# A change to a kernel

A Trainium2 kernel in raw Bass. Each change is traced through the code before it is run; then its result is given, and at the end why.

## The inputs

From the reference program:

~~~python
D_MODEL = 1024
BATCH = 1
SEQ = 512
DEPTH = 1
CHUNK = 64
CONV_CH = D_MODEL
CONV_WIDTH = 31
SG_WIDTH = D_MODEL
SG_HEADS = 8
SG_HEAD_DIM = SG_WIDTH // SG_HEADS
SG_BLOCK = 128
N_GROUPS = 4
EXPERTS_PER_GROUP = 8
N_EXPERTS = N_GROUPS * EXPERTS_PER_GROUP
TOP_K = 2
D_EXPERT = D_MODEL // 2
EXPERT_BLOCK = 256
IN_COLS = 2 * CONV_CH + 2 * SG_WIDTH + 2 * D_MODEL
EPS = 1e-6
N_HEADS_A = 8
HEAD_DIM_A = 64
N_IDX_HEADS = 16
IDX_DIM = 64
TOPK_MAX = 256
N_HEADS_B = 8
QK_NOPE_DIM = 64
QK_ROPE_DIM = 32
V_DIM_B = 64
Q_LORA = 384
KV_LORA = 256
D_MIX = N_HEADS_A * HEAD_DIM_A + N_HEADS_B * V_DIM_B
D_FF = 2816
ROPE_THETA = 10000.0
Q_BLOCK = 128
PROJ_SIZES = (
    N_HEADS_A * HEAD_DIM_A,
    HEAD_DIM_A,
    HEAD_DIM_A,
    N_IDX_HEADS * IDX_DIM,
    IDX_DIM,
    N_IDX_HEADS,
    Q_LORA,
    KV_LORA,
    QK_ROPE_DIM,
)
D_PROJ = sum(PROJ_SIZES)
_drawn_inputs = setup_inputs
def setup_inputs(seed=0):
    out = dict(first_inputs(seed))
    for name, value in second_inputs(seed + 1).items():
        if name != "x":
            out[name + "_2"] = value
    return out
def setup_inputs(seed=0):
    import zlib
    import numpy as np
    out = dict(_drawn_inputs(seed))
    spreads = {}
    factors = {'conv_ln_g': 2.897,
     'sg_ln_g': 3.708,
     'sg_ln_b': 3.307,
     'b_sg': 4.55,
     'b_router_group': 3.818,
     'b_router_expert': 4.312,
     'g_q_lat_2': 5.801,
     'g_kv_lat_2': 3.269,
     'g_ffn2_2': 3.158}
    for name, (base, spread) in spreads.items():
        noise = np.random.default_rng([zlib.crc32(name.encode()), seed]).standard_normal(out[name].shape)
        drawn = base * np.exp(spread * noise) if base else spread * noise
        out[name] = __import__('jax').numpy.asarray(drawn.astype(out[name].dtype))
    for name, factor in factors.items():
        out[name] = (out[name] * factor).astype(out[name].dtype)
    return out
~~~

## The kernel

This version passes the check below. Parts that the changes do not touch are left out, as marked.

~~~python
from contextlib import ExitStack
import numpy as np
import concourse.bass as bass
from concourse import mybir
P = 128
T = 512
TT = T // P
D = 1024
KT = D // P
EPS = 1e-6
CONV_W = 31
PAD = CONV_W - 1
HEADS_SG = 8
DVE_CONV = 6
N_OWN = D // P - DVE_CONV
SG_CHUNK = 64
GROUPS, PER_GROUP = 4, 8
EXPERTS = GROUPS * PER_GROUP
D_EXP = 512
TOP = 2
CAP, CAP_BITS = 64, 6
PASSES = (TOP * T) // CAP + EXPERTS
FF = 2816
FT = FF // P
HALF = D // 2
HALF_T = T // 2
BIG = 1.0e5
NEG = -1.0e30
FAR = -3.0e38
MARK = -3.3e38
AWAY = 99.0
HA, HDA, HI, HB = 8, 64, 16, 8
NOPE, ROPE, VB = 64, 32, 64
QL, KVL = 384, 256
C_QA, C_KA, C_VA, C_QI = 0, 512, 576, 640
C_KI, C_WI, C_CQ, C_CKV, C_KR = 1664, 1728, 1744, 2128, 2384
NARROW = 384
TOPK = 128
RAW, SPLIT = 4, 2
WSLOTS = 3
CK, CN = 2, 512
F32 = mybir.dt.float32
F32R = mybir.dt.float32r
I32 = mybir.dt.int32
ALU = mybir.AluOpType
ACT = mybir.ActivationFunctionType
AX = mybir.AxisListType
C_IN, G_IN, N_IN = 0, 0, 12
C_SGO, G_SGO = 48, 12
C_CVO, G_CVO = 56, 14
C_WO, G_WO = 64, 16
C_UP = [72, 186]
G_UP = [18, 38]
N_UP = 11
C_DN = [116, 230]
G_DN = [29, 49]
C_MIX, G_MIX, N_MIX = 158, 31, 5
C_MO, G_MO = 178, 36
PRODUCTS = ("A11B11", "S3T3", "A12B21", "S2T2", "A22T4", "S1T1", "S4B22")
QUARTERS = {0: (0, 0), 2: (1, 0), 6: (1, 1)}
# ... lines 61 to 67 stand in the diff
K_CB = 640
K_IOTA = 1152
K_TOK = 1216
K_HALF = 1220
K_CA = 1224
K_SA, K_CBT, K_SB = K_CA + T, K_CA + 2 * T, K_CA + 3 * T
K_N = K_CA + 4 * T
K_Q = K_N
K_I2 = K_Q + P + 2 * T
K_ALL = K_I2 + T
def constants():
    c = np.zeros((P, K_ALL), np.float32)
    p = np.arange(P)
    c[:, K_ID:K_ID + P] = np.eye(P)
    c[:, K_ONE:K_ONE + P] = 1
    c[:, K_UP:K_UP + P] = p[:, None] < p[None, :]
    def rotation(starts, half):
        m = np.zeros((P, P), np.float32)
        for s in starts:
            for j in range(half):
                m[s + half + j, s + j] = -1
                m[s + j, s + half + j] = 1
        return m
    c[:, K_RA:K_RA + P] = rotation((0, HDA), HDA // 2)
    c[:, K_RB:K_RB + P] = rotation((NOPE,), ROPE // 2)
    c[:, K_CB + 384:K_CB + 512] = np.where(p[None, :] <= p[:, None], 0, NEG)
    c[:, K_IOTA:K_IOTA + 64] = np.arange(64)
    c[:, K_TOK:K_TOK + TT] = p[:, None] + P * np.arange(TT)
    c[:, K_HALF] = p // CAP
    def angles(dim):
        inv = np.float32(10000.0) ** (-np.arange(0, dim, 2, dtype=np.float32) / np.float32(dim))
        return np.arange(T, dtype=np.float32)[None, :] * inv.astype(np.float32)[:, None]
    a = angles(HDA)[p % (HDA // 2)]
    c[:, K_CA:K_CA + T], c[:, K_SA:K_SA + T] = np.cos(a), np.sin(a)
    b = angles(ROPE)[p % (ROPE // 2)]
    rope = ((p >= NOPE) & (p < NOPE + ROPE))[:, None]
    c[:, K_CBT:K_CBT + T] = np.where(rope, np.cos(b), 1)
    c[:, K_SB:K_SB + T] = np.where(rope, np.sin(b), 0)
    c[:, K_Q:K_Q + P] = rotation(range(0, P, ROPE), ROPE // 2)
    c[:, K_Q + P:K_Q + P + T], c[:, K_Q + P + T:K_I2] = np.cos(b), np.sin(b)
    c[:, K_I2:K_ALL] = 2 * np.arange(T)
    return c
def program(nc, A, out):
    with ExitStack() as ctx:
        def sb(name, n, dt=F32):
            return ctx.enter_context(nc.sbuf_tensor(name, [P, n], dt))
        def sem(name):
            return ctx.enter_context(nc.semaphore(name))
        NR = GROUPS + EXPERTS
        const = sb("const", K_N)
        vec = sb("vec", 432)
        wr_ = sb("w_router", KT * NR + NR)
        scatter_row = sb("scatter_row", PASSES + 4, I32)
        sched = sb("schedule", 2 * PASSES + 3 + EXPERTS, I32)
        e_int = sb("expert_of_pass", 2 * PASSES, I32)
        mix_gain = sb("mix_gain", 8)
        g_cur = [sb(f"gather_now{b}", 1, I32) for b in range(2)]
        s_cur = [sb(f"scatter_now{b}", 1, I32) for b in range(2)]
        pos_i = sb("slot_of_token", TT * TOP, I32)
        row_gain = sb("gathered_row_gain", 8)
        gather_row = sb("gather_row", PASSES + 4, I32)
        eps_t = sb("eps", 3)
        sb("up_to_a_boundary", 5)
        xT_ = sb("xT", KT * T)
        raw_ = sb("w_raw", RAW * CK * CN)
        with nc.sbuf_tensor("expert_down_third", [P, 2 * SPLIT * CK * CN], F32) as wd3_:
            pass
        whi_ = sb("w_hi", SPLIT * CK * CN, F32R)
        wlo_ = sb("w_lo", SPLIT * CK * CN, F32R)
        stat_mean = sb("stat_mean", T)
        stat_std = sb("stat_std", T)
        eps_col = eps_t[:, 0:1]
        sq_ = sb("sq", 2 * T)
        junk = sb("unused_squares", T)
        def tiles(t, n=T):
            return t[:, :].rearrange("p (k n) -> p k n", n=n)
        xT, sq = tiles(xT_), tiles(sq_)
        raw = raw_[:, :].rearrange("p (s k n) -> p s k n", s=RAW, k=CK)
        whi = whi_[:, :].rearrange("p (s k n) -> p s k n", s=SPLIT, k=CK)
        wlo = wlo_[:, :].rearrange("p (s k n) -> p s k n", s=SPLIT, k=CK)
# ... lines 148 to 172 left out
        with ExitStack() as c1:
# ... lines 174 to 178 left out
            with ExitStack() as c2:
                act_ = c2.enter_context(nc.sbuf_tensor("products", [P, FT * T], F32))
                s2_ = c2.enter_context(nc.sbuf_tensor("token_sums_2", [P, N_UP * HALF_T], F32))
                s4_ = c2.enter_context(nc.sbuf_tensor("token_sums_4", [P, N_UP * HALF_T], F32))
                dx_ = c2.enter_context(nc.sbuf_tensor("down_operands", [P, DSLOTS * 4 * HALF_T], F32R))
                s1_ = c2.enter_context(nc.sbuf_tensor("token_sums_1", [P, N_UP * HALF_T], F32))
# ... lines 185 to 202 left out
        dxh, dxl = (dx_[:, :].rearrange("p (s f k n) -> p s f k n", s=DSLOTS, f=2, k=CK)[:, :, f] for f in range(2))
# ... lines 204 to 251 left out
        w_lo = sem("w_lo_ready")
        w_used = sem("w_used")
# ... lines 254 to 301 left out
        def square(eng, src, gain=1.0):
            if cnt["sq_act"] >= 2:
                eng.wait_ge(sq_u, cnt["sq_act"] - 1)
            eng.activation(sq[:, cnt["sq_act"] % 2, :], src, ACT.Square, scale=gain).then_inc(sq_r, 1)
            cnt["sq_act"] += 1
        def squares(eng, src, tile_wait, n=KT, gain=None):
            for k in range(n):
                tile_wait(k)
                square(eng, src[:, k, :], 1.0 if gain is None else gain[:, k:k + 1])
# ... lines 311 to 328 left out
        def rows_ready(eng, stage, half, t):
            if stage % 2 and half and t != 1:
                eng.wait_ge(x1_r, rows_before(stage, 1) + (1 if t else 2))
            elif stage % 2 or t == TT - 1:
# ... lines 333 to 335 left out
        def turn_half(eng, bt, half, ready=None, ts=range(TT)):
            for t in ts:
                if ready is not None:
# ... lines 339 to 352 left out
        def square_row(eng, out, src, total):
            eng.wait_ge(rsq_r, cnt["rsq"])
            eng.activation(out, src, ACT.Square, accum_out=total).then_inc(rsq_r, 1)
# ... lines 356 to 395 left out
        def load_chunk(eng, c, slot, src, second=None, n2=0):
            if not isinstance(c, int) or c >= RAW:
                eng.wait_ge(w_lo, c - RAW + 1)
            if second is None:
                eng.dma_start(raw[:, slot, :, :], src).then_inc(w_raw[slot], 16)
            else:
                eng.dma_start(raw[:, slot, :, 0:CN // 2], src).then_inc(w_raw[slot], 16)
                eng.dma_start(raw[:, slot, :, CN // 2:CN], second).then_inc(w_raw2[slot], 16)
        def split_hi(eng, c0, k, i=0, step=0, up=None, n=CN):
            slot = (c0 + k) % RAW
            eng.wait_ge(w_raw[slot], 16 * ((c0 + k) // RAW + 1) + i * (16 * step // RAW))
            if up is not None:
                eng.wait_ge(w_raw2[slot], 16 * (up // RAW + 1) + i * (16 * step // RAW))
            if step or c0 + k >= SPLIT:
                eng.wait_ge(w_used, c0 + k - SPLIT + 1 + i * step)
            eng.activation(whi[:, (c0 + k) % SPLIT, :, 0:n], raw[:, slot, :, 0:n], ACT.Copy).then_inc(w_hi, 1)
        def split_lo(eng, c0, k, i=0, step=0, n=CN):
            slot, s = (c0 + k) % RAW, (c0 + k) % SPLIT
            eng.wait_ge(w_hi, c0 + k + 1 + i * step)
            eng.tensor_tensor(wlo[:, s, :, 0:n], raw[:, slot, :, 0:n], whi[:, s, :, 0:n].bitcast(F32),
                              ALU.subtract).then_inc(w_lo, 1)
# ... lines 417 to 420 left out
        def mul_chunk(eng, c0, k, g, kts, xh, xl, first, last, i=0, step=0, ms=range(4)):
            s = (c0 + k) % SPLIT
            eng.wait_ge(w_lo, c0 + k + 1 + i * step)
# ... lines 424 to 428 left out
            mm.then_inc(w_used, 1)
        def mul_group(eng, c0, g, xh, xl, i=0, step=0):
            if step or g >= 2:
                eng.wait_ge(evac[g % 2], seen(g) - 1 + i * (step // 8))
            for k in range(4):
                mul_chunk(eng, c0, k, g, (2 * k, 2 * k + 1), xh, xl, k == 0, k == 3, i, step)
        def mul_groups(eng, c0, g0, n, xh, xl):
# ... lines 436 to 439 left out
            if pairs - lo > 1:
                with eng.Fori(lo, pairs) as i:
# ... lines 442 to 456 left out
        def stat(o, t=None):
            return small[:, o:o + TT] if t is None else small[:, o + t:o + t + 1]
        def row(name, n):
            src = A[name]
            src = src.rearrange("o h q -> o (h q)") if len(src.shape) == 3 else src
            return src.to_broadcast([P, n])
        def x1_ready(eng, half, t):
            rows_ready(eng, 0, half, t)
        def sp_vectors(sp):
            for name, (o, n) in at.items():
                src = A[name]
                src = src.rearrange("(k p) -> k p", p=P) if len(src.shape) == 1 else \
                    src.rearrange("o (k p) -> (o k) p", p=P)
                sp.dma_start(vec_rows[o % P:o % P + n, o // P, :], src).then_inc(vec_in, 16)
# ... lines 471 to 530 left out
        def mul_rows(eng, c, g, kts, xh, xl, first, last):
            s = c % SPLIT
            eng.wait_ge(w_lo, c + 1)
# ... lines 534 to 542 left out
            mm.then_inc(w_used, 1)
        def pe_block1(pe):
# ... lines 545 to 577 left out
            def turn_rows(src, t):
                b = (4, 6, 0, 2)[t]
                for k in range(KT):
                    mm = pe.transpose(psum[:, b + k // 4, (k % 4) * P:(k % 4 + 1) * P], src[:, k, t * P:(t + 1) * P], ident)
# ... lines 582 to 611 left out
            def first_chunk():
                s = C_IN % SPLIT
                pe.wait_ge(w_lo, C_IN + 1)
# ... lines 615 to 619 left out
                mm.then_inc(w_used, 1)
# ... lines 621 to 691 left out
        def act_block1(act):
            def read_group(g):
                act.wait_ge(w_used, C_IN + 4 * g + 4)
# ... lines 695 to 721 left out
            def square_rows(src, i, mean, sum_):
# ... lines 723 to 725 left out
                act.activation(row_squares, src[:, t, :], ACT.Square, bias=stat(mean, t), accum_out=stat(sum_, t)).then_inc(
# ... lines 727 to 823 left out
        def dve_block1(dve):
# ... lines 825 to 845 left out
            def read_glu(g):
                dve.wait_ge(w_used, C_IN + 4 * g + 4)
# ... lines 848 to 853 left out
            done = [0]
            def convolve(n):
                for i in range(done[0], min(done[0] + n, KT * (CONV_W - 1))):
# ... lines 857 to 866 left out
                done[0] += n
# ... lines 868 to 895 left out
            def read_gated(g, name, gate_):
                dve.wait_ge(w_used, 4 * g + 4)
# ... lines 898 to 972 left out
        def residual_rows(dve, stage, half, used, scale=None, ts=range(TT)):
            g = ROWS_G[stage] + half
            for t in ts:
                if t < TT - 1:
                    dve.wait_ge(row_done, (TT - 1) * (stage + half) + stage // 2 + t + 1)
                else:
                    dve.wait_ge(w_used, used)
                rows = rows_tok[:, t, half * HALF:half * HALF + HALF]
                if scale is None:
# ... lines 982 to 986 left out
        moe = {n: sem("moe_" + n) for n in (
            "h_tok", "h_dram", "routed", "table",
            "tables", "x_t", "x", "gu", "act", "prod", "h_t", "h", "y", "pass", "done", "begun", "sums", "drained", "pair", "prepared", "hot", "spread", "gu_half")}
# ... lines 990 to 1036 left out
        def expert_rows(name, e, k):
            src = A[name].rearrange("o e (h p k) n -> (o e) p h k n", p=P, k=k)
            return src[e] if isinstance(e, int) else src[bass.ds(e, 1)].rearrange("o p h k n -> p (o h) k n")
        def load_gate_up(sp, e, b, hs=(0, 1)):
            for h in hs:
                landed = (w_gu, w_gu2)[h]
                for w, name in enumerate(("w_expert_gate", "w_expert_up")):
                    src = A[name].rearrange("o e (h p k) n -> (o e) h p k n", p=P, k=KT // 2)
                    src = src[e, h] if isinstance(e, int) else src[bass.ds(e, 1), h].rearrange("o p k n -> p (o k) n")
                    sp.dma_start(wgu[b][:, w, h * KT // 2:(h + 1) * KT // 2, :], src).then_inc(landed[b], 16)
# ... lines 1047 to 1057 left out
        def sp_moe(sp):
            sp.wait_ge(w_used, C_WO)
# ... lines 1060 to 1064 left out
            sp.wait_ge(w_used, C_WO + 8)
# ... lines 1066 to 1074 left out
            def end_of(i, b):
                o = S_END + WSLOTS * i + b
                place = sched[0:1, o:o + 1] if isinstance(i, int) else sched[0:1, bass.ds(o, 1)]
# ... lines 1078 to 1088 left out
            with sp.Fori(1, EXPERTS // WSLOTS) as i:
# ... lines 1090 to 1095 left out
            sp.wait_ge(moe["done"], 1)
# ... lines 1097 to 1103 left out
        def logits_part(pe, k):
            if k < 4:
                pe.wait_ge(xt_a, k + 1)
            elif k % 2 == 0:
# ... lines 1108 to 1116 left out
        def pe_moe(pe):
# ... lines 1118 to 1141 left out
            def turn(n, b):
                pe.wait_ge(gathered[b], 16 * (n // 2 + 1) if isinstance(n, int) else n * 8 + (16 - 8 * b))
                if not isinstance(n, int) or n >= 2:
# ... lines 1145 to 1148 left out
            def gate_up(n, b, w, halfway, turns):
                for k in range(KT):
                    if k == KT // 2:
                        if halfway is not None:
# ... lines 1153 to 1161 left out
            def down(n, b, w):
# ... lines 1163 to 1168 left out
            def turns_of(n):
                return pe.value_load(sched[0:1, n:n + 1] if isinstance(n, int) else sched[0:1, bass.ds(S_TURN + n, 1)],
                                     min_val=0, max_val=EXPERTS // WSLOTS)
            def slot_of(n):
                return pe.value_load(sched[0:1, S_SLOT + n:S_SLOT + n + 1] if isinstance(n, int)
# ... lines 1174 to 1193 left out
            def second_half(n, b):
                turns, slot = turns_of(n), slot_of(n)
                def down_of(w):
                    pe.wait_ge(w_dn[w], turns * 16 + 16)
                    down(n, b, w)
                pe.wait_ge(moe["h"], n + 1)
                if not isinstance(n, int) or n >= 2:
# ... lines 1201 to 1214 left out
            pe.sem_inc(moe["pass"], 1)
# ... lines 1216 to 1225 left out
            with pe.Fori(1, PASSES // 2) as i:
# ... lines 1227 to 1250 left out
        def act_moe(act):
# ... lines 1252 to 1267 left out
            def pass2(n, b):
                act.wait_ge(moe["gu"], n + 2)
                if not isinstance(n, int) or n >= 2:
# ... lines 1271 to 1279 left out
            with act.Fori(1, PASSES // 2) as i:
# ... lines 1281 to 1293 left out
        def dve_moe(dve):
            dve.wait_ge(tables_in, 48)
            dve.tensor_tensor(both_gains, gain_of("norm_final_g"), gain_of("g_ffn1_2"), ALU.mult).then_inc(gain_r, 1)
            dve.wait_ge(w_lo, C_WO + 8)
# ... lines 1298 to 1416 left out
            def weighted(n, b):
                dve.wait_ge(moe["pass"], n + 2)
                if not isinstance(n, int) or n >= 2:
                    dve.wait_ge(scattered[b], (n - b) * 8)
                w = row_weight[:, n:n + 1] if isinstance(n, int) else row_weight[:, bass.ds(n, 1)]
# ... lines 1422 to 1433 left out
            with dve.Fori(1, PASSES // 2) as i:
# ... lines 1435 to 1437 left out
            n = last_pair(dve)
            h_in(n, 0)
            product(n + 1, 1)
            dve.sem_inc(moe["drained"], 1)
            for t in range(TT):
                sum_rows(dve, t)
        def sum_rows(dve, t):
            dve.wait_ge(y_in[t], 16)
            dve.tensor_tensor(rows_tok[:, t, :], y_tok[:, t, 0, :], rows_tok[:, t, :], ALU.add).then_inc(moe["pair"], 1)
            dve.wait_ge(moe["pair"], 2 * t + 1)
            dve.tensor_tensor(rows_tok[:, t, :], y_tok[:, t, 1, :], rows_tok[:, t, :], ALU.add).then_inc(moe["pair"], 1)
        def sum_last(dve, t):
            dve.wait_ge(moe["spread"], t + 1)
            dve.wait_ge(moe["pair"], 2 * t + 2)
            b = (4 + 2 * t) % 8
            if t < TT - 1:
                dve.tensor_tensor(rows_tok[:, t, :], psum[:, b:b + 2, :].rearrange("p b n -> p (b n)"), rows_tok[:, t, :],
                                  ALU.add).then_inc(moe["sums"], 1)
                return
            for q in range(2):
                cols = slice(q * T, q * T + T)
                dve.tensor_tensor(rows_tok[:, t, cols], psum[:, b + q, :], rows_tok[:, t, cols], ALU.add).then_inc(
                    moe["sums"], 1)
        def pool_moe(pool):
            pool.wait_ge(lg_u, KT)
            pool.memset(ar1[:, 24576:25600], 0.0).then_inc(idx_r, 1)
            pool.wait_ge(moe["tables"], 1)
            pool.wait_ge(moe["h_dram"], 16 * TT)
            def gather(n, b):
                if not isinstance(n, int) or n >= 2:
                    pool.wait_ge(moe["x_t"], n - 1)
                if isinstance(n, int) and n < 2:
                    now = gather_row[:, n:n + 1]
                    pool.sem_inc(idx_r, 1)
                else:
                    g = gather_row[:, n:n + 1] if isinstance(n, int) else gather_row[:, bass.ds(n, 1)]
                    now = g_cur[b][:, 0:1]
                    pool.tensor_copy(g_cur[b][:, :], g).then_inc(idx_r, 1)
                    pool.wait_ge(idx_r, 4 if isinstance(n, int) and n == 2 else 2 * n - 1)
                pool.sem_inc(moe["begun"], 1)
                pool.indirect_dma_start(xg[b], None, h_dram[:, :], bass.IndirectOffsetOnAxis(ap=now, axis=0),
                                        bounds_check=2 * T - 1, oob_is_err=False).then_inc(gathered[b], 16)
            def scatter(n, b):
                s = scatter_row[:, n:n + 1] if isinstance(n, int) else scatter_row[:, bass.ds(n, 1)]
                if not isinstance(n, int) or n >= 2:
                    pool.wait_ge(scattered[b], (n - b) * 8)
                pool.tensor_copy(s_cur[b][:, :], s).then_inc(idx_r, 1)
                pool.wait_ge(idx_r, 2 * n + 6)
                pool.wait_ge(moe["y"], n + 1)
                pool.sem_inc(moe["begun"], 1)
                pool.indirect_dma_start(y_dram[:, :], bass.IndirectOffsetOnAxis(ap=s_cur[b][:, 0:1], axis=0), y_row[b], None,
                                        bounds_check=2 * TOP * T - 1, oob_is_err=False).then_inc(scattered[b], 16)
            pool.wait_ge(moe["prepared"], 64)
            pool.wait_ge(idx_r, 1)
            gather(0, 0)
            gather(1, 1)
            gather(2, 0)
            pool.wait_ge(moe["tables"], 2)
            def two(i):
                for b in range(2):
                    gather(2 * i + 3 + b, 1 - b)
                    scatter(2 * i + b, b)
            two(0)
            total = pool.value_load(sched[0:1, S_END + EXPERTS - 1:S_END + EXPERTS], min_val=EXPERTS, max_val=PASSES)
            with pool.Fori(1, PASSES // 2) as i:
                with pool.If(i * 2 + 2 < total):
                    two(i)
            n = last_pair(pool)
            for b in range(2):
                pool.wait_ge(scattered[b], n * 8)
                pool.wait_ge(gathered[b], n * 8 + (32 - 16 * b))
            pool.sem_inc(moe["done"], 1)
            pool.wait_ge(moe["prepared"], 80)
            for b in range(2):
                pool.tensor_copy(token_col[:, b:b + 1], gather_row[:, bass.ds(n + b, 1)]).then_inc(idx_r, 1)
                pool.wait_ge(idx_r, 2 * n + 5 + 2 * b)
                pool.sem_inc(moe["begun"], 1)
                pool.tensor_scalar(hot_of[b], junk[:, :], const[:, K_HALF:K_HALF + 1], token_col[:, b:b + 1], ALU.add,
                                   ALU.is_equal).then_inc(idx_r, 1)
            pool.wait_ge(idx_r, 2 * n + 8)
# ... lines 1518 to 1524 stand in the diff
        dx_lo = sem("down_operand_lo_ready")
        first_kept = sem("down_first_product_kept")
        joined = sem("down_sums_joined")
        fscaled_r = sem("ffn_gate_scaled")
        fprod_r = sem("ffn_products_scaled")
        diag = ar3[:, 24576:25088]
        kept = sq_[:, :].rearrange("p (t n) -> p t n", t=2)
        row_junk = ar3[:, 8192:9216]
        over_root = stat_std[:, :].unsqueeze(1).to_broadcast([P, 2, T])
        def pair_size(m):
            return min(CK, N_UP - CK * m)
        def down_weights(j):
            return A[f"w{j + 1}_down_2"].rearrange("o (k e p) n -> p e (o k) n", e=2, p=P)
        def weight_quarter(down, m, e, half):
            return down[:, e, CK * m:CK * m + pair_size(m), half * CN:half * CN + CN]
        def term(j, n, m):
            return terms[j][n][:, CK * m:CK * m + pair_size(m), :]
        def weights_of(down, j, prod, m):
            if prod in QUARTERS:
                return weight_quarter(down, m, *QUARTERS[prod])
            return term(j, TERM_OF[prod], m)
        def raw_of_down(j, x):
            return raw[:, (C_DN[j] + x) % RAW, 0:pair_size(x % N_CH), :]
        def operand_of(x):
            prod, m = x // N_CH, x % N_CH
            ks, first, second = slice(CK * m, CK * m + pair_size(m)), slice(0, HALF_T), slice(HALF_T, T)
            return (act[:, ks, 0, first], act[:, ks, 0, second], act[:, ks, 1, first], s2[:, ks, :],
                    act[:, ks, 1, second], s1[:, ks, :], s4[:, ks, :])[prod]
        def down_slots(x):
            s, n = x % DSLOTS, pair_size(x % N_CH)
            third = hlo_[:, 4 * T:8 * T].rearrange("p (f k n) -> p f k n", f=2, k=CK)
            high, low = (whi[:, s], wlo[:, s]) if s < SPLIT else (third[:, 0], third[:, 1])
            return high[:, 0:n, :], low[:, 0:n, :], dxh[:, s, 0:n, :], dxl[:, s, 0:n, :]
        def sp_ffn(sp, j):
            gate = A[f"w{j + 1}_gate_2"].rearrange("o (k p) n -> p (o k) n", p=P)
            up = A[f"w{j + 1}_up_2"].rearrange("o (k p) n -> p (o k) n", p=P)
            down = A[f"w{j + 1}_down_2"].rearrange("o (k p) n -> p (o k) n", p=P)
            H = CN // 2
            def load_group(g, i=0, ks=range(4)):
                c = (g + 2 * i) * H
                cols = slice(c, c + H) if isinstance(c, int) else bass.ds(c, H)
                for k in ks:
                    load_chunk(sp, C_UP[j] + 4 * g + k + 8 * i, (C_UP[j] + k) % RAW, gate[:, 2 * k:2 * k + 2, cols],
                               up[:, 2 * k:2 * k + 2, cols])
            if j == 0:
                sp.wait_ge(moe["drained"], 1)
                load_group(0, ks=(0,))
                sp.wait_ge(moe["spread"], 1)
                load_group(0, ks=(1,))
                sp.wait_ge(moe["spread"], TT)
                load_group(0, ks=(2, 3))
                load_group(1)
            with sp.Fori(1 - j, N_UP // 2) as i:
                for g in range(2):
# ... lines 1579 to 1585 stand in the diff
                sp.dma_start(raw[:, (C_DN[j] + x) % RAW, 0:pair_size(m), :], weights_of(down, j, prod, m)).then_inc(
                    w_raw[(C_DN[j] + x) % RAW], 16)
            if j:
                sp.wait_ge(joined, 16)
# ... lines 1590 to 1614 stand in the diff
                k = g + 2 * i
                k = slice(k, k + 1) if isinstance(k, int) else bass.ds(k, 1)
                n = N_SUM_OPS * j + 4 * g + 8 * i
                a11, a12 = act[:, k, 0, 0:HALF_T], act[:, k, 1, 0:HALF_T]
                a21, a22 = act[:, k, 0, HALF_T:T], act[:, k, 1, HALF_T:T]
                pool.tensor_tensor(a21, a11, a21, ALU.subtract).then_inc(sums_r, 1)
                pool.wait_ge(sums_r, n + 1)
                pool.tensor_tensor(s2[:, k, :], a22, a21, ALU.add).then_inc(sums_r, 1)
                pool.wait_ge(sums_r, n + 2)
# ... lines 1624 to 1635 stand in the diff
                turn_half(pe, 4, 0, lambda t: pe.wait_ge(moe["sums"], max(t + 1, 2)))
                hold_clock(pe, 0, 2)
                def second_halves(t):
                    pe.wait_ge(lo_r, 4 * KT + 4)
                    pe.wait_ge(moe["sums"], TT + 1)
                first_group(pe, C_UP[j], G_UP[j], 4, second_halves, 3)
            else:
                first_group(pe, C_UP[j], G_UP[j], 6, lambda t: group_read(pe, G_MO + 1), 2)
            mul_groups(pe, C_UP[j] + 4, G_UP[j] + 1, N_UP - 1, hhi, hlo)
            banks = (4, 6, 0, 2, 4, 0, 2)
            group_read(pe, G_DN[j] - 2)
            for x in range(N_DN):
                prod, m = x // N_CH, x % N_CH
                if m == 0:
                    if prod == 2:
                        group_read(pe, G_DN[j] - 1)
                    if prod == 4:
                        pe.wait_ge(first_kept, j + 1)
                        pe.wait_ge(joined, 8 * j + 1)
                    if prod == 5:
                        pe.wait_ge(joined, 8 * j + 4)
                    if prod == 6:
                        pe.wait_ge(joined, 8 * j + 5)
                pe.wait_ge(w_lo, C_DN[j] + x + 1)
                pe.wait_ge(dx_lo, N_DN * j + x + 1)
                w_h, w_l, x_h, x_l = down_slots(x)
                n = pair_size(m)
                order = [(a, t) for t in range(2) for a in range(n)] if m == N_CH - 1 else \
                    [(a, t) for a in range(n) for t in range(2)]
                for a, t in order:
                    f, o = slice(t * P, t * P + P), psum[:, banks[prod] + t, :]
                    begin, end = m == 0 and a == 0, m == N_CH - 1 and a == n - 1
                    pe.matmul(o, x_h[:, a, f], w_h[:, a, :], start=begin, stop=False)
                    pe.matmul(o, x_l[:, a, f], w_h[:, a, :], start=False, stop=False)
                    mm = pe.matmul(o, x_h[:, a, f], w_l[:, a, :], start=False, stop=end)
                    if x == N_DN - 1 and t == 0:
                        mm.then_inc(row_done, 1)
                mm.then_inc(w_used, 1)
                if j == 0 and x == 6 * N_CH + 2:
                    group_read(pe, G_DN[0])
                    turn_half(pe, 4, 0)
        def act_ffn(act, j):
            def gate(g, i=0):
                act.wait_ge(fscaled_r, N_UP * j + g + 1 + 2 * i)
                act.activation(gated[:, g % 2, :, :], gated[:, g % 2, :, :], ACT.Silu).then_inc(fgate_r, 1)
            def group(g, i=0, step=0, ks=range(4)):
                for k in ks:
                    if k == 3 and g:
                        gate(g - 1, i)
                    split_hi(act, C_UP[j] + 4 * g, k, i, step, up=16 + 4 * N_UP * j + 4 * g + k)
            group(0, ks=(0,))
            if j == 0:
                for t in range(TT):
                    if t == TT - 1:
                        act.wait_ge(gain_r, 2)
                        turned_high(act, 4, 4, both_gains, range(4))
                    act.wait_ge(moe["sums"], t + 1 if t < TT - 1 else TT + 1)
                    square_row(act, row_junk, rows_tok[:, t, :], stat(X_SQ, t))
                group(0, ks=(1,))
                act.wait_ge(rsq_r, cnt["rsq"])
                act.activation(stat(X_INV), stat(X_SQ), ACT.Sqrt, bias=eps_col, scale=1.0 / D).then_inc(rroot_r, 1)
                group(0, ks=(2,))
                turned_high(act, 4, 4, both_gains, range(4, KT))
                for t in range(TT):
                    if t == 2:
                        group(0, ks=(3,))
                    act.wait_ge(x3_r, t + 1)
                    square_row(act, row_junk, rows_tok[:, t, :], stat(V_SQ, t))
                act.wait_ge(rsq_r, cnt["rsq"])
                act.activation(stat(V_INV), stat(V_SQ), ACT.Sqrt, bias=eps_col, scale=1.0 / D).then_inc(rroot_r, 1)
            else:
                square_half(act, 2, 1, range(TT - 1))
                group(0, ks=(1,))
                square_half(act, 2, 1, (TT - 1,))
                root_of_halves(act, 5)
                group(0, ks=(2,))
                turned_high(act, 6, 4, gain_of("g_ffn2_2"), range(4, KT))
                group(0, ks=(3,))
            group(1, ks=(0, 1))
            group(1, ks=(2, 3))
            group(2)
            with act.Fori(1, (N_UP - 1) // 2) as i:
                for g in (1, 2):
                    group(g, i, 8)
            for x in range(N_DN):
                prod, m = x // N_CH, x % N_CH
                w_h, _, x_h, _ = down_slots(x)
                r = C_DN[j] + x
                act.wait_ge(w_raw[r % RAW], 16 * (r // RAW + 1))
                act.wait_ge(w_used, C_DN[j] + (x - 1 if x < SPLIT else x - 2 if x >= DSLOTS else 0))
                act.activation(w_h, raw_of_down(j, x), ACT.Copy).then_inc(w_hi, 1)
                if prod == 0:
                    group_read(act, G_UP[j] + min(CK * m + CK, N_UP) - 1)
                else:
                    act.wait_ge(sums_r, N_SUM_OPS * j + 4 * min(CK * m + CK, N_UP))
                act.activation(x_h, operand_of(x), ACT.Copy).then_inc(dx_hi, 1)
                if x == 2:
                    gate(N_UP - 1)
                if x == N_CH + 2:
                    act.wait_ge(w_used, C_DN[j] + N_CH)
# ... lines 1736 to 1738 left out
                if j == 0 and x == 6 * N_CH + 4:
                    act.wait_ge(w_lo, C_DN[0] + 6 * N_CH)
                    turned_high(act, 5, 4, gain_of("g_mix_2"), range(4))
        def dve_ffn(dve, j):
            def scaled(g, i=0):
                dve.wait_ge(w_used, C_UP[j] + 4 * g + 4 + 8 * i)
                b = 4 * ((G_UP[j] + g) % 2)
                dve.tensor_tensor(gated[:, g % 2, :, :], psum[:, b:b + 2, :], over_root, ALU.mult).then_inc(fscaled_r, 1)
            def products(g, i=0):
                dve.wait_ge(fgate_r, N_UP * j + g + 1 + 2 * i)
                b = 4 * ((G_UP[j] + g) % 2) + 2
                dve.tensor_tensor(gated[:, g % 2, :, :], gated[:, g % 2, :, :], over_root, ALU.mult).then_inc(fprod_r, 1)
                dve.wait_ge(fprod_r, N_UP * j + g + 1 + 2 * i)
                kt = 2 * g + 4 * i
                kt = slice(kt, kt + 2) if isinstance(kt, int) else bass.ds(kt, 2)
                dve.tensor_tensor(act_tiles[:, kt, :], gated[:, g % 2, :, :], psum[:, b:b + 2, :],
                                  ALU.mult).then_inc(evac[g % 2], 1)
            def group(g, i=0, step=0):
                for k in range(4):
                    if k == 1 and g == 1 and isinstance(i, int):
                        spread_read(dve, 1 + 2 * j, 4)
                    split_lo(dve, C_UP[j] + 4 * g, k, i, step)
# ... lines 1761 to 1793 left out
            with dve.Fori(1, (N_UP - 1) // 2) as i:
# ... lines 1795 to 1798 left out
            def add_bank(used, b, rows, scale=0.5):
                dve.wait_ge(w_used, C_DN[j] + used)
# ... lines 1801 to 1805 left out
            def after(x):
                if x == 2:
                    products(N_UP - 1)
# ... lines 1809 to 1819 left out
                if x == 4 * N_CH + 2:
                    dve.wait_ge(w_used, C_DN[j] + 4 * N_CH)
# ... lines 1822 to 1842 left out
            def last_rows():
                for t in range(2):
                    if t == 0:
                        dve.wait_ge(row_done, 2 * (TT - 1) * (j + 1) + j + 1)
                    else:
                        dve.wait_ge(w_used, C_DN[j] + N_DN)
# ... lines 1849 to 1851 left out
            for x in range(N_DN):
                w_h, w_l, x_h, x_l = down_slots(x)
                if x == 2:
                    scaled(N_UP - 1)
                dve.wait_ge(w_hi, C_DN[j] + x + 1)
                dve.tensor_tensor(w_l, raw_of_down(j, x), w_h.bitcast(F32), ALU.subtract).then_inc(w_lo, 1)
# ... lines 1858 to 1935 left out
        def sp_mix(sp):
            wv = A["w_in_2"].rearrange("o (k p) n -> p (o k) n", p=P)
            def cols(k, dst, src, n, s):
                slot = (C_MIX + k) % RAW
                sp.dma_start(raw[:, slot, :, dst:dst + n], wv[:, 2 * (k % 4):2 * (k % 4) + 2, src:src + n]).then_inc(s, 16)
            with nc.allow_non_contiguous_dma(reason="narrow columns"):
                for k in range(4):
                    sp.wait_ge(w_lo, C_MIX + k - RAW + 1)
                    cols(k, 0, C_KA, 64, w_raw[(C_MIX + k) % RAW])
                    for dst, src, n in ((64, C_KI, 64), (128, C_VA, 64), (192, C_KR, ROPE), (224, C_WI, 2 * HI),
                                        (256, C_CKV, P)):
                        cols(k, dst, src, n, kv_cols[k % 4])
# ... lines 1948 to 1950 left out
            for k in range(12, 16):
                sp.wait_ge(w_lo, C_MIX + k - RAW + 1)
                cols(k, 0, C_CKV + P, P, w_raw[(C_MIX + k) % RAW])
                cols(k, P, C_CQ, QL, kv_cols[k % 4])
            sp.wait_ge(w_used, C_MIX)
# ... lines 1956 to 1969 left out
            for g in range(2):
                for k in range(4):
                    load_chunk(sp, C_MO + 4 * g + k, (C_MO + k) % RAW,
                               wo[:, 2 * MO_K[k]:2 * MO_K[k] + 2, CN * g:CN * g + CN])
                    if g == 1 and k == 1:
                        sp.wait_ge(w_used, C_MIX + 20)
# ... lines 1976 to 2029 left out
        def pe_mix(pe):
            first_group(pe, C_MIX, G_MIX, 5, lambda t: group_read(pe, G_DN[0] + 1), 2, range(3))
            def rotate_rows(rs):
                group_read(pe, G_MIX + rot_group[rs[0]])
                for r in rs:
                    src, kind = ropes[r]
                    pe.matmul(psum[:, rot_bank[r], :], rot_of[kind], src, start=True, stop=True).then_inc(mx["rot"], 1)
# ... lines 2037 to 2121 left out
            for u in range(len(units) + 6):
# ... lines 2123 to 2126 left out
                elif u < len(units) and u % 2 == 0:
# ... lines 2128 to 2240 left out
        def dve_mix(dve):
            dsts = [ar3[:, 2560:4096], ar3[:, 18688:20736], ar3[:, 20736:22784], ar3[:, 4096:6144], ar3[:, 0:2048]]
            def read_group(g):
                dve.wait_ge(w_used, C_MIX + 4 * g + 4)
# ... lines 2245 to 2263 left out
            def rotated(r):
                src = ropes[r][0]
                dve.wait_ge(mx["rot_read"], r + 1)
                dve.wait_ge(mx["cos"], r + 1)
                if r:
                    dve.tensor_tensor(src, cos_at(r), pr[:, r % 3, :], ALU.add).then_inc(mx["rope"], 1)
# ... lines 2270 to 2315 left out
            done = 0
            def choose_to(n):
                nonlocal done
                while done < n:
                    choose(done)
                    done += 1
# ... lines 2322 to 2417 left out
        def pool_mix(pool):
            pool.wait_ge(tables_in, 48)
            pool.wait_ge(w_used, C_MIX)
# ... lines 2421 to 2502 left out
        def _(pool):
            pool_block1(pool)
            pool_terms(pool, 0)
# ... lines 2506 to 2552 left out
~~~

## The check

Each version is built for the chip and then run in the instruction-level simulator with its race detector on. The run must end, and the outputs must be finite and agree with the reference within bounds. A version can fail by a data race, a semaphore race, a deadlock, NaN or inf, wrong values, a read of memory that it has not written, or a refusal by the build. The simulator fills memory that was never written with NaN and refuses most reads of bytes that still belong to an earlier tile.

## Change 1, to the kernel above

~~~diff
--- before.py
+++ after.py
@@ -61,7 +61,9 @@
 TERM_OF = {1: 0, 3: 1, 4: 2, 5: 3}
 N_CH = (N_UP + 1) // 2
 N_DN = len(PRODUCTS) * N_CH
-DSLOTS, TERMS = 3, 16 * 8 * N_CH
+DSLOTS, TERMS = 3, 16 * 4 * N_CH
+TERM_STEPS = ((0, (0, 1)), (1, (0, 0)), (2, (1, 0)), (3, (0, 1)), (0, (1, 1)), (3, (0, 0)), (1, 0), (2, 1))
+TERMS_FROM = 16
 ROWS_G = (G_WO, G_DN[0], G_MO, G_DN[1])
 TURNED = (19, 32, 39)
 K_ID, K_ONE, K_UP, K_RA, K_RB = 0, 128, 256, 384, 512
@@ -1518,7 +1520,7 @@
             pool.sem_inc(moe["hot"], 2)
         fgate_r = sem("ffn_gate_ready")
         sums_r = sem("token_sums_ready")
-        terms_r = [sem(f"weight_terms_ready{j}") for j in range(2)]
+        terms_r = [sem(f"weight_terms_ready{n}") for n in range(2)]
         terms = [[nc.dram_tensor(f"weight_terms{j}{n}", (P, N_UP, CN), F32, kind="Internal").ap() for n in range(4)]
                  for j in range(2)]
         dx_hi = sem("down_operand_hi_ready")
@@ -1579,7 +1581,8 @@
                     load_group(g, i)
             load_group(N_UP - 1)
             down = down_weights(j)
-            sp.wait_ge(terms_r[j], TERMS)
+            for done in terms_r:
+                sp.wait_ge(done, TERMS * (j + 1))
             for x in range(N_DN):
                 prod, m = x // N_CH, x % N_CH
                 sp.wait_ge(w_lo, C_DN[j] + x - RAW + 1)
@@ -1590,25 +1593,19 @@
                 sp.dma_start(sq_[:, :], A["g_final_2"].rearrange("(o d) -> o d", o=1).to_broadcast([P, D])).then_inc(
                     tables_in, 16)
         N_SUM_OPS = 4 * N_UP
+        def term_step(pool, j, n):
+            step, m = n // N_CH, n % N_CH
+            down = down_weights(j)
+            to, source = TERM_STEPS[step]
+            src = weight_quarter(down, m, *source) if isinstance(source, tuple) else term(j, source, m)
+            done = terms_r[n % 2]
+            pool.wait_ge(done, TERMS * j + 16 * (n // 2))
+            pool.dma_start(term(j, to, m), src, accum_op=ALU.add if step >= 4 else ALU.bypass).then_inc(done, 16)
         def pool_terms(pool, j):
-            down = down_weights(j)
-            def term_dma(n, src, step=None):
-                for m in range(N_CH):
-                    pool.dma_start(term(j, n, m), src(m), accum_op=ALU.bypass if step is None else ALU.add).then_inc(
-                        terms_r[j], 16)
-            def quarter(e, half):
-                return lambda m: weight_quarter(down, m, e, half)
-            term_dma(0, quarter(0, 1))
-            term_dma(1, quarter(0, 0))
-            term_dma(2, quarter(1, 0))
-            term_dma(3, quarter(0, 1))
-            pool.wait_ge(terms_r[j], 4 * N_CH * 16)
-            term_dma(0, quarter(1, 1), 1)
-            term_dma(3, quarter(0, 0), 1)
-            pool.wait_ge(terms_r[j], 6 * N_CH * 16)
-            term_dma(1, lambda m: term(j, 0, m), 1)
-            pool.wait_ge(terms_r[j], 7 * N_CH * 16)
-            term_dma(2, lambda m: term(j, 1, m), 1)
+            if j == 0:
+                pool.wait_ge(w_used, TERMS_FROM)
+            for n in range(8 * N_CH):
+                term_step(pool, j, n)
         def pool_ffn(pool, j):
             def token_sums(g, i=0):
                 pool.wait_ge(evac[g % 2], seen(G_UP[j] + g) + i)
@@ -1624,12 +1621,17 @@
                 pool.tensor_tensor(s4[:, k, :], s2[:, k, :], a12, ALU.subtract).then_inc(sums_r, 1)
                 pool.tensor_tensor(s1[:, k, :], s2[:, k, :], a11, ALU.subtract).then_inc(sums_r, 1)
             if j == 0:
-                pool_terms(pool, 1)
-            token_sums(0)
-            token_sums(1)
-            with pool.Fori(1, (N_UP - 1) // 2) as i:
-                for g in range(2):
-                    token_sums(g, i)
+                for g in range(N_UP - 1):
+                    for n in range(5 * g, min(5 * g + 5, 8 * N_CH)):
+                        term_step(pool, 1, n)
+                    token_sums(g)
+            else:
+                token_sums(0)
+                token_sums(1)
+                with pool.Fori(1, (N_UP - 1) // 2) as i:
+                    for g in range(2):
+                        token_sums(g, i)
+            pool.wait_ge(w_lo, C_DN[j] + N_CH)
             token_sums(N_UP - 1)
         def pe_ffn(pe, j):
             if j == 0:
~~~

### Trace

1. Hunks in order.
 - Constants: `TERMS` goes from 16·8·N_CH to 16·4·N_CH. `TERM_STEPS` (eight entries) and `TERMS_FROM = 16` are new.
 - `terms_r`: still two semaphores, now indexed by DMA parity instead of by j. The DRAM `terms` are unchanged.
 - `sp_ffn`: one wait becomes two, each for `TERMS * (j + 1)`.
 - `term_step` and `pool_terms`: 48 single DMAs, each behind its own wait, with a start wait on `w_used`.
 - `pool_ffn`: for j=0 the terms of j=1 are interleaved with ten unrolled `token_sums`. For both j there is a new wait on `w_lo` before the last `token_sums`.

2. Counts. N_UP = 11, so N_CH = 6 and N_DN = 42. `for n in range(8 * N_CH)` gives n = 0..47, 24 of each parity. Each DMA adds 16, so each semaphore gains 24·16 = 384 per j, and TERMS = 16·4·6 = 384. After j=1 both stand at 768, the value SP awaits.

3. Are the term sums the same as before? Old order: 0←(0,1), 1←(0,0), 2←(1,0), 3←(0,1), then 0+=(1,1), 3+=(0,0), 1+=term0, 2+=term1. `TERM_STEPS` lists exactly these, and `ALU.add if step >= 4` starts adding at the fifth. `isinstance(source, tuple)` separates quarters from term indices, and the int sources 0 and 1 belong to steps 6 and 7. The values agree.

4. Can an accumulate run beside an earlier access of its bytes? The Trainium skill on DMA engines says that two DMAs on one queue are not ordered, and that an accumulate loses a write landing in between, so here the semaphore wait has to order them. DMA n waits `TERMS * j + 16 * (n // 2)` on its own parity.
 - First trips: n=0 waits 0, n=1 waits 0 on the other semaphore, n=2 waits 16, which is all of n=0.
 - n=24 (step 4, m=0) waits 192 on semaphore 0: n=0,2,..,22 have landed, including n=0, which wrote term0 chunk 0.
 - n=25 waits 192 on semaphore 1: n=1 has landed.
 - n=30+m accumulates onto n=18+m, a distance of 12.
 - n=36+m reads term0 from n=24+m and adds to term1 from n=6+m, distances 12 and 30.
 - n=42+m reads term1 from n=36+m, distance 6, and adds to term2 from n=12+m, distance 30.
 Every distance is a multiple of 6, hence even, so the parity always matches. For the last, n=47 waits 16·23 = 368 on semaphore 1, covering n=41. Different chunks m are disjoint k ranges, the last of size 1. WAR is covered too: term0 is not rewritten after step 4, nor term1 after step 6.

5. Can different increments meet one wait? At most one DMA per semaphore is in flight, because n waits for the full count of all its parity predecessors. That meets the one-semaphore-per-in-flight-slot rule. Across j: j=1, n=0 waits 384 on semaphore 0, and n=1 waits 384 on semaphore 1. SP's j=0 wait for 384 therefore can be reached only by j=0's increments, and later ones only raise it. SP's j=1 wait for 768 needs all 24 of j=1. A wait for 0 at the start holds trivially.

6. Does `pool.wait_ge(w_used, TERMS_FROM)` block? Pool has finished `pool_block1`. Block one's readers wait for `C_IN + 4 * g + 4` over N_IN=12 groups, so `w_used` passes 16 within block one. Nothing in `pool_terms` feeds those matmuls: its only products are DRAM terms, read by SP in `sp_ffn`. Pool reaches `pool_moe` later than before, but its DMAs complete on their own.

7. Unrolled j=0 loop. g runs 0..9 and n ranges over 5g..5g+4, with the last trip 45..47, so all 48 are issued. The old code ran g=0,1 and then g+2i for i=1..4, that is 2..9: the same set.
 - `n = N_SUM_OPS * j + 4 * g + 8 * i` with i=0 gives 4g, for g=5: 20. The old form with g=1, i=2 gave 4+16 = 20.
 - `pool.wait_ge(evac[g % 2], seen(G_UP[j] + g) + i)`: the old form for group 5 was seen(19)+2, now seen(23). The body of `seen` is left out, but `mul_group` waits `seen(g) - 1` for arbitrary g and adds one per pair, and the printed `token_sums(N_UP - 1)` uses seen(28) directly. A per-parity count fits both.
 - Slices are `slice(k, k+1)` up to 9, inside 11.
 - The `sums_r` waits 4g+1 and 4g+2 need every prior increment, so a21 has landed before s2 reads it, and s2 before s4 and s1 read it.

8. Could the interleaving starve someone? `term_step` waits only on DMA completions. ACT at prod ≥ 1 waits on `sums_r`, and that merely comes later. SP needs the terms of j=0 for the j=0 down weights, and those were issued before `pool_moe`. SP needs the terms of j=1 only in `sp_ffn(1)`, and all were issued before j=0's `token_sums(9)`. No cycle.

9. New wait `pool.wait_ge(w_lo, C_DN[j] + N_CH)`: 122 for j=0, 236 for j=1. Is it reachable without `token_sums(10)`? It is met when DVE subtracts for x=5.
 - ACT x=5 waits `w_raw`, and SP's load for x=5 waits `w_lo` C_DN+2.
 - ACT also waits `w_used` C_DN+3, meaning PE finished x=2.
 - PE x=0..2 waits `w_lo` and `dx_lo`.
 - The operand copies for x=0..5 are prod 0, whose branch is `group_read`, not `sums_r`. The most they need is group 10's evacuation, from `products(N_UP - 1)` in `after(2)`.
 - That needs `gate(10)` at ACT x=2 and `scaled(10)` at DVE x=2, neither using Pool.
 - ACT's first `sums_r` wait is x=6, asking 8. The wait for 44 is x=11, after its own w_hi. The wait closes before either.
 Lines 1809 to 1819 of `after` are left out and cannot be judged. The printed parts show no earlier use of `token_sums(10)`.

10. Does the later `token_sums(10)` collide with readers? It rewrites a21 of tile 10 and writes s2, s4 and s1 of tile 10. Prod 0 reads `act[:, ks, 0, first]`, which is a11 and only read here as well. Later products come behind `sums_r` 44·j+44. DVE's low parts come after ACT's high copy. No overlap.

11. Build rules. The DMAs remain GpSimd-issued, accumulation is allowed there, and the dtypes are unchanged fp32. No SBUF is added. `done` in `sp_ffn` shadows nothing used there. `term_step` uses `weight_quarter`, `term` and `down_weights`, all defined before it.

12. Weighing. No fault was found. The riskiest new access is the accumulate of step 7 reading term1 six DMAs after it was written. It is closed by `pool.wait_ge(done, TERMS * j + 16 * (n // 2))` with N_CH even. The remaining doubt lies in the unseen `after` lines and `seen`. The forecast is a pass.

Verdict before the run: it passes the check (chance of passing: 90 in 100).

### Result

The version passed the check. It also gave the right result on a Trainium2 chip.

## Why change 1 passed

A near version failed with a semaphore race:

~~~text
SemaphoreRace: Pool (I-1040) waits for semaphore $200 weight_terms_ready0 >= 16, which can be met by Pool (I-1037) (incremented it to 16) and also by Pool (I-1038) (incremented it to 32): on hardware the wait may pass after either.
~~~

From that version to this one:

~~~diff
--- before.py
+++ after.py
@@ -62,7 +62,7 @@
 N_CH = (N_UP + 1) // 2
 N_DN = len(PRODUCTS) * N_CH
-DSLOTS, TERMS = 3, 16 * 8 * N_CH
+DSLOTS, TERMS = 3, 16 * 4 * N_CH
 TERM_STEPS = ((0, (0, 1)), (1, (0, 0)), (2, (1, 0)), (3, (0, 1)), (0, (1, 1)), (3, (0, 0)), (1, 0), (2, 1))
-TERMS_AHEAD, TERMS_FROM = 2, 16
+TERMS_FROM = 16
 ROWS_G = (G_WO, G_DN[0], G_MO, G_DN[1])
 TURNED = (19, 32, 39)
@@ -1521,5 +1521,5 @@
         fgate_r = sem("ffn_gate_ready")
         sums_r = sem("token_sums_ready")
-        terms_r = [sem(f"weight_terms_ready{j}") for j in range(2)]
+        terms_r = [sem(f"weight_terms_ready{n}") for n in range(2)]
         terms = [[nc.dram_tensor(f"weight_terms{j}{n}", (P, N_UP, CN), F32, kind="Internal").ap() for n in range(4)]
                  for j in range(2)]
@@ -1582,5 +1582,6 @@
             load_group(N_UP - 1)
             down = down_weights(j)
-            sp.wait_ge(terms_r[j], TERMS)
+            for done in terms_r:
+                sp.wait_ge(done, TERMS * (j + 1))
             for x in range(N_DN):
                 prod, m = x // N_CH, x % N_CH
@@ -1598,9 +1599,7 @@
             to, source = TERM_STEPS[step]
             src = weight_quarter(down, m, *source) if isinstance(source, tuple) else term(j, source, m)
-            if n in (4 * N_CH, 6 * N_CH, 7 * N_CH):
-                pool.wait_ge(terms_r[j], 16 * n)
-            elif n >= TERMS_AHEAD:
-                pool.wait_ge(terms_r[j], 16 * (n - TERMS_AHEAD + 1))
-            pool.dma_start(term(j, to, m), src, accum_op=ALU.add if step >= 4 else ALU.bypass).then_inc(terms_r[j], 16)
+            done = terms_r[n % 2]
+            pool.wait_ge(done, TERMS * j + 16 * (n // 2))
+            pool.dma_start(term(j, to, m), src, accum_op=ALU.add if step >= 4 else ALU.bypass).then_inc(done, 16)
         def pool_terms(pool, j):
             if j == 0:
~~~

The place most likely to break is the throttle inside `term_step`. The near version kept two term DMAs in flight on one semaphore. At n=2 it waited for 16·(2−2+1)=16, while n=0 and n=1 were both outstanding. Either could supply that 16, as the message says: I-1037 and I-1038 against the wait I-1040 (likely n=0, n=1 and n=2's wait). The Trainium skill on DMA engines gives the rule: when two DMAs in flight share a semaphore, a wait for the first alone is unsafe, because early increments from the second can fill the first's count.

This version selects `done = terms_r[n % 2]` and waits `TERMS * j + 16 * (n // 2)`. That value equals every earlier increment on that semaphore, so at most one DMA per semaphore is open when it is waited on, and each wait has one meaning.

The same wait orders the data. All dependent pairs lie 6, 12, 24 or 30 DMAs apart. These are even distances, so the parity matches, and n=47 waits 368, which covers n=41. The semaphores now run on across both j, each reaching 384 and then 768, and SP waits for `TERMS * (j + 1)` on both.

In the near version the early wait only limited depth. The waits at n=24, 36 and 42 asked for everything issued so far, so its term data looks safe by the code; its values on a chip: not run.

The trace in hindsight. The forecast was right. Steps 4 and 5 decided it: step 4 recounts each producer distance and finds the same parity, and step 5 shows one DMA in flight per semaphore, the exact point where the near version failed. Step 2's counts, 24 per parity and 384 per j, recompute correctly, as do the 122 and 236 of step 9. Step 7 rested on the left-out body of `seen`, step 6 on the left-out `pool_block1`, and step 9 on the left-out lines of `after`. The passing run settles those doubts for the simulator, and the chip run gave the right result too.

To carry over. When a change limits how many DMAs are in flight, check that each wait counts every increment on its semaphore that is ordered neither after the wait nor after the increments it counts. When DMAs alternate between two semaphores, check too that each dependent pair falls on the same one or is otherwise waited for.
